# Flat storage of each weight chunk's high and low halves, in SBUF and in the kept DRAM copy, with the scheduler's cost for those transfers retuned

A Trainium2 kernel in Tile, reviewed for correctness before it was run.

## The reference

~~~python
import math
import jax, jax.numpy as jnp
from jax import lax
import numpy as np
D_MODEL = 1024
BATCH = 1
SEQ = 2048
DEPTH = 2
N_MIXERS = 2
N_GDN_LAYERS = (DEPTH + N_MIXERS - 1) // N_MIXERS
N_GLA_LAYERS = DEPTH // N_MIXERS
CHUNK = 64
CONV_K = 4
GDN_HEADS = 8
GDN_DK = 128
GDN_DV = 256
GDN_KEY = GDN_HEADS * GDN_DK
GDN_VAL = GDN_HEADS * GDN_DV
GDN_QKV = 2 * GDN_KEY + GDN_VAL
GDN_IN = GDN_QKV + GDN_VAL + 2 * GDN_HEADS
GLA_HEADS = 4
GLA_DK = 128
GLA_DV = 256
GLA_KEY = GLA_HEADS * GLA_DK
GLA_VAL = GLA_HEADS * GLA_DV
GLA_RANK = 16
GLA_GATE_NORM = 16.0
GLA_IN = 2 * GLA_KEY + 2 * GLA_VAL + GLA_RANK
DEEP_ALPHA = (2.0 * DEPTH) ** 0.25
DEEP_BETA = (8.0 * DEPTH) ** -0.25
LN_EPS = 1e-5
RMS_EPS = 1e-6
L2_EPS = 1e-6
kernel_name = "hybrid_gdn_gla_deepnorm"
def layer_norm(x, g, b):
    xf = x.astype(jnp.float32)
    mu = jnp.mean(xf, -1, keepdims=True)
    xc = xf - mu
    var = jnp.mean(xc * xc, -1, keepdims=True)
    y = xc * lax.rsqrt(var + LN_EPS) * g.astype(jnp.float32) + b.astype(jnp.float32)
    return y.astype(x.dtype)
def gated_rmsnorm(o, w, gate):
    o = o * lax.rsqrt(jnp.mean(o * o, -1, keepdims=True) + RMS_EPS)
    return o * w.astype(jnp.float32) * jax.nn.silu(gate.astype(jnp.float32))
def l2norm(t):
    return t * lax.rsqrt(jnp.sum(t * t, -1, keepdims=True) + L2_EPS)
def causal_conv_silu(x, w):
    y = lax.conv_general_dilated(
        x, w[:, None, :].astype(x.dtype), window_strides=(1,), padding=[(CONV_K - 1, 0)],
        dimension_numbers=('NWC', 'WIO', 'NWC'), feature_group_count=x.shape[-1])
    return jax.nn.silu(y)
def to_chunks(t):
    B, T, H, d = t.shape
    return t.reshape(B, T // CHUNK, CHUNK, H, d).transpose(0, 3, 1, 2, 4)
def from_scan_chunks(o):
    N, B, H, C, d = o.shape
    return o.transpose(1, 0, 3, 2, 4).reshape(B, N * C, H, d)
def gated_delta_rule(q, k, v, g, beta):
    B, T, H, dk = q.shape
    dv = v.shape[-1]
    q = to_chunks(q) * (dk ** -0.5)
    k = to_chunks(k)
    v = to_chunks(v)
    g = to_chunks(g[..., None])[..., 0]
    beta = to_chunks(beta[..., None])
    gc = jnp.cumsum(g, axis=-1)
    causal = jnp.tril(jnp.ones((CHUNK, CHUNK), bool))
    strict = jnp.tril(jnp.ones((CHUNK, CHUNK), bool), -1)
    diff = gc[..., :, None] - gc[..., None, :]
    decay = jnp.where(causal, jnp.exp(jnp.where(causal, diff, 0.0)), 0.0)
    kb = k * beta
    A = jnp.where(strict, jnp.einsum('bhncd,bhnsd->bhncs', kb, k) * decay, 0.0)
    eye = jnp.eye(CHUNK, dtype=A.dtype)
    rhs = jnp.concatenate([v * beta, kb * jnp.exp(gc)[..., None]], axis=-1)
    uw = lax.linalg.triangular_solve(A + eye, rhs, left_side=True, lower=True, unit_diagonal=True)
    u, w = uw[..., :dv], uw[..., dv:]
    qk = jnp.einsum('bhncd,bhnsd->bhncs', q, k) * decay
    q_dec = q * jnp.exp(gc)[..., None]
    k_dec = k * jnp.exp(gc[..., -1:] - gc)[..., None]
    g_last = jnp.exp(gc[..., -1])
    def step(S, inp):
        qk_n, qd_n, w_n, u_n, kd_n, gl_n = inp
        v_new = u_n - jnp.einsum('bhcd,bhde->bhce', w_n, S)
        o = jnp.einsum('bhcd,bhde->bhce', qd_n, S) + jnp.einsum('bhcs,bhse->bhce', qk_n, v_new)
        S = S * gl_n[..., None, None] + jnp.einsum('bhcd,bhce->bhde', kd_n, v_new)
        return S, o
    xs = tuple(jnp.moveaxis(a, 2, 0) for a in (qk, q_dec, w, u, k_dec, g_last))
    S0 = jnp.zeros((B, H, dk, dv), jnp.float32)
    _, o = lax.scan(step, S0, xs)
    return from_scan_chunks(o)
def gla_chunked(q, k, v, gk):
    B, T, H, dk = q.shape
    dv = v.shape[-1]
    q = to_chunks(q) * (dk ** -0.5)
    k = to_chunks(k)
    v = to_chunks(v)
    b = jnp.cumsum(to_chunks(gk), axis=3)
    causal = jnp.tril(jnp.ones((CHUNK, CHUNK), bool))[:, :, None]
    def step(S, inp):
        q_n, k_n, v_n, b_n = inp
        diff = b_n[:, :, :, None, :] - b_n[:, :, None, :, :]
        decay = jnp.exp(jnp.where(causal, diff, -jnp.inf))
        A = jnp.einsum('bhcsd,bhsd->bhcs', q_n[:, :, :, None, :] * decay, k_n)
        o = jnp.einsum('bhcd,bhde->bhce', q_n * jnp.exp(b_n), S) + jnp.einsum('bhcs,bhse->bhce', A, v_n)
        b_last = b_n[:, :, -1]
        S = S * jnp.exp(b_last)[..., None] + jnp.einsum(
            'bhcd,bhce->bhde', k_n * jnp.exp(b_last[:, :, None, :] - b_n), v_n)
        return S, o
    xs = tuple(jnp.moveaxis(a, 2, 0) for a in (q, k, v, b))
    S0 = jnp.zeros((B, H, dk, dv), jnp.float32)
    _, o = lax.scan(step, S0, xs)
    return from_scan_chunks(o)
def gdn_mixer(x, w_in, conv_w, a_log, dt_bias, norm_w, w_out):
    B, T, _ = x.shape
    f32 = jnp.float32
    p = x @ w_in
    qkv = causal_conv_silu(p[..., :GDN_QKV], conv_w)
    rest = p[..., GDN_QKV:]
    gate = rest[..., :GDN_VAL].reshape(B, T, GDN_HEADS, GDN_DV)
    b_logit = rest[..., GDN_VAL:GDN_VAL + GDN_HEADS].astype(f32)
    a_logit = rest[..., GDN_VAL + GDN_HEADS:].astype(f32)
    q = l2norm(qkv[..., :GDN_KEY].reshape(B, T, GDN_HEADS, GDN_DK).astype(f32))
    k = l2norm(qkv[..., GDN_KEY:2 * GDN_KEY].reshape(B, T, GDN_HEADS, GDN_DK).astype(f32))
    v = qkv[..., 2 * GDN_KEY:].reshape(B, T, GDN_HEADS, GDN_DV).astype(f32)
    beta = jax.nn.sigmoid(b_logit)
    g = -jnp.exp(a_log.astype(f32)) * jax.nn.softplus(a_logit + dt_bias.astype(f32))
    o = gated_delta_rule(q, k, v, g, beta)
    o = gated_rmsnorm(o, norm_w, gate)
    return o.reshape(B, T, GDN_VAL).astype(x.dtype) @ w_out
def gla_mixer(x, w_in, w_gk_up, b_gk, norm_w, w_out):
    B, T, _ = x.shape
    f32 = jnp.float32
    p = x @ w_in
    q = p[..., :GLA_KEY].reshape(B, T, GLA_HEADS, GLA_DK).astype(f32)
    k = p[..., GLA_KEY:2 * GLA_KEY].reshape(B, T, GLA_HEADS, GLA_DK).astype(f32)
    v = p[..., 2 * GLA_KEY:2 * GLA_KEY + GLA_VAL].reshape(B, T, GLA_HEADS, GLA_DV).astype(f32)
    gate = p[..., 2 * GLA_KEY + GLA_VAL:2 * GLA_KEY + 2 * GLA_VAL].reshape(B, T, GLA_HEADS, GLA_DV)
    gk_low = p[..., 2 * GLA_KEY + 2 * GLA_VAL:]
    gk_logit = (gk_low @ w_gk_up).astype(f32) + b_gk.astype(f32)
    gk = (jax.nn.log_sigmoid(gk_logit) / GLA_GATE_NORM).reshape(B, T, GLA_HEADS, GLA_DK)
    o = gla_chunked(q, k, v, gk)
    o = gated_rmsnorm(o, norm_w, gate)
    return o.reshape(B, T, GLA_VAL).astype(x.dtype) @ w_out
def setup_inputs(seed: int = 0) -> dict:
    key = jax.random.key(seed)
    ks = jax.random.split(key, 16)
    f32 = jnp.float32
    def nrm(k, shape, s):
        return jax.random.normal(k, shape, f32) * s
    NA, NB, D = N_GDN_LAYERS, N_GLA_LAYERS, D_MODEL
    x = nrm(ks[0], (BATCH, SEQ, D), 1.0)
    gdn_col = jnp.concatenate([jnp.ones((2 * GDN_KEY,), f32), jnp.full((GDN_VAL,), DEEP_BETA, f32),
                               jnp.ones((GDN_VAL + 2 * GDN_HEADS,), f32)])
    gdn_w_in = nrm(ks[1], (NA, D, GDN_IN), D ** -0.5) * gdn_col
    gdn_conv_w = nrm(ks[2], (NA, CONV_K, GDN_QKV), CONV_K ** -0.5)
    gdn_a_log = jnp.log(jax.random.uniform(ks[3], (NA, GDN_HEADS), f32, 1.0, 16.0))
    dt = jnp.exp(jax.random.uniform(ks[4], (NA, GDN_HEADS), f32, math.log(1e-3), math.log(1e-1)))
    gdn_dt_bias = dt + jnp.log(-jnp.expm1(-dt))
    gdn_norm_w = 1.0 + nrm(ks[5], (NA, GDN_DV), 0.02)
    gdn_w_out = nrm(ks[6], (NA, GDN_VAL, D), (GDN_VAL ** -0.5) * DEEP_BETA)
    gla_col = jnp.concatenate([jnp.ones((2 * GLA_KEY,), f32), jnp.full((GLA_VAL,), DEEP_BETA, f32),
                               jnp.ones((GLA_VAL + GLA_RANK,), f32)])
    gla_w_in = nrm(ks[7], (NB, D, GLA_IN), D ** -0.5) * gla_col
    gla_w_gk_up = nrm(ks[8], (NB, GLA_RANK, GLA_KEY), GLA_RANK ** -0.5)
    gla_b_gk = nrm(ks[9], (NB, GLA_KEY), 0.1)
    gla_norm_w = 1.0 + nrm(ks[10], (NB, GLA_DV), 0.02)
    gla_w_out = nrm(ks[11], (NB, GLA_VAL, D), (GLA_VAL ** -0.5) * DEEP_BETA)
    ln_g = 1.0 + nrm(ks[12], (DEPTH, D), 0.02)
    ln_b = nrm(ks[13], (DEPTH, D), 0.02)
    return {"x": x, "gdn_w_in": gdn_w_in, "gdn_conv_w": gdn_conv_w, "gdn_a_log": gdn_a_log,
            "gdn_dt_bias": gdn_dt_bias, "gdn_norm_w": gdn_norm_w, "gdn_w_out": gdn_w_out,
            "gla_w_in": gla_w_in, "gla_w_gk_up": gla_w_gk_up, "gla_b_gk": gla_b_gk,
            "gla_norm_w": gla_norm_w, "gla_w_out": gla_w_out, "ln_g": ln_g, "ln_b": ln_b}
def reference(x, gdn_w_in, gdn_conv_w, gdn_a_log, gdn_dt_bias, gdn_norm_w, gdn_w_out,
              gla_w_in, gla_w_gk_up, gla_b_gk, gla_norm_w, gla_w_out, ln_g, ln_b):
    for i in range(DEPTH):
        j = i // N_MIXERS
        if i % N_MIXERS == 0:
            y = gdn_mixer(x, gdn_w_in[j], gdn_conv_w[j], gdn_a_log[j], gdn_dt_bias[j],
                          gdn_norm_w[j], gdn_w_out[j])
        else:
            y = gla_mixer(x, gla_w_in[j], gla_w_gk_up[j], gla_b_gk[j], gla_norm_w[j], gla_w_out[j])
        x = layer_norm(DEEP_ALPHA * x + y, ln_g[i], ln_b[i])
    return x
_drawn_inputs = setup_inputs
def setup_inputs(seed=0):
    import zlib
    import numpy as np
    out = dict(_drawn_inputs(seed))
    spreads = {}
    factors = {'gdn_norm_w': 8.0, 'gla_b_gk': 6.168, 'gla_norm_w': 8.0}
    for name, (base, spread) in spreads.items():
        noise = np.random.default_rng([zlib.crc32(name.encode()), seed]).standard_normal(out[name].shape)
        drawn = base * np.exp(spread * noise) if base else spread * noise
        out[name] = __import__('jax').numpy.asarray(drawn.astype(out[name].dtype))
    for name, factor in factors.items():
        out[name] = (out[name] * factor).astype(out[name].dtype)
    return out
~~~

## The kernel before

This version passed the check below.

Parts that the change does not touch are left out, as marked.

~~~python
from contextlib import ExitStack
import concourse.bass as bass
import concourse.tile as tile
from concourse import mybir
from concourse._compat import with_exitstack
F32 = mybir.dt.float32
F32R = mybir.dt.float32r
I32 = mybir.dt.int32
BF16 = mybir.dt.bfloat16
AF = mybir.ActivationFunctionType
ALU = mybir.AluOpType
PSUM = bass.MemoryType.PSUM
DRAM = bass.MemoryType.DRAM
P = 128
D = 1024
KC = D // P
SEQ = 2048
TG = 512
NG = SEQ // TG
NC = TG // P
H1, H2 = 8, 4
DV = 256
QKV = 4096
ALPHA = 4.0 ** 0.25
NORM = 0.5 * DV ** 0.5 / ALPHA
Q_NORM = P * DV * 1e-6
LEVELS = (1, 2, 4, 8, 16, 32, 64)
C_ID, C_TRI, C_BLK, C_LV = 0, 1, 2, 3
N_CST = C_LV + 5
def shape_constants(np):
    i = np.arange(P)[:, None]
    j = np.arange(P)[None, :]
    c = np.zeros((P, N_CST, P), np.float32)
    c[:, C_ID] = i == j
    c[:, C_TRI] = i <= j
    c[:, C_BLK] = (i // 32) == (j // 32)
    for n, s in enumerate(LEVELS[:5]):
        c[:, C_LV + n] = (i // (2 * s) == j // (2 * s)) & (i % (2 * s) < s) & (j % (2 * s) >= s)
    return c.reshape(P, N_CST * P)
class Tracked:
    __slots__ = ("tag", "slots", "slot", "seen", "left", "psum", "at", "rank", "given")
    def __init__(self, tag, slots, psum, at, rank):
        self.tag, self.slots, self.psum, self.at, self.rank = tag, slots, psum, at, rank
        self.slot, self.seen, self.left, self.given = None, [], 0, None
class View:
    __slots__ = ("of", "proto", "steps")
    def __init__(self, of, proto, steps=()):
        self.of, self.proto, self.steps = of, proto, steps
    def then(self, name, *args, **kw):
        return View(self.of, getattr(self.proto, name)(*args, **kw), self.steps + ((name, args, kw),))
    def __getitem__(self, key):
        return self.then("__getitem__", key)
    def rearrange(self, pattern, **kw):
        return self.then("rearrange", pattern, **kw)
    def unsqueeze(self, at):
        return self.then("unsqueeze", at)
    def broadcast_to(self, shape):
        return self.then("broadcast_to", shape)
    def bitcast(self, dt):
        return self.then("bitcast", dt)
    @property
    def shape(self):
        return self.proto.shape
    @property
    def dtype(self):
        return self.proto.dtype
    def real(self):
        ap = self.of.slots[self.of.slot][:]
        for name, args, kw in self.steps:
            ap = getattr(ap, name)(*args, **kw)
        return ap
    def box(self):
        if self.of.psum:
            return (0, P, 0, 1 << 20)
        ap, off = self.proto.ap, self.proto.offset
        pitch = self.of.slots[0].shape[1]
        if ap[0][0] != pitch:
            return (0, P, 0, 1 << 20)
        f0 = off % pitch
        return (off // pitch, off // pitch + ap[0][1], f0, f0 + 1 + sum((n - 1) * s for s, n in ap[1:]))
class Op:
    __slots__ = ("key", "call", "name", "args", "kw", "prio", "cost", "lag", "deps", "users", "waits", "ready",
                 "views", "fresh", "start", "at", "func", "unit")
def size_of(shape):
    n = 1
    for k in shape[1:]:
        n *= k
    return n
class Recorder:
    def __init__(self):
        self.ops, self.rank, self.unit, self.tags = [], 0, 0, {}
        self.last, self.after = {}, None
    def engine(self, engine, key):
        return Recorded(self, engine, key)
    def note(self, engine, key, name, args, kw, also, behind):
        op = Op()
        op.key, op.name, op.args, op.kw, op.call = key, name, args, kw, getattr(engine, name)
        op.at = len(self.ops)
        op.prio, op.unit = (self.rank, op.at), self.unit
        views = [a for a in (*args, *kw.values()) if isinstance(a, View)]
        every = [a for a in (*args, *kw.values()) if isinstance(a, (View, bass.AP))]
        dst = every[0]
        outs = [dst] + ([kw["accum_out"]] if "accum_out" in kw else [])
        op.deps, op.users, op.views, op.fresh = {}, [], [], []
        for v in views:
            t = v.of
            write = any(v is o for o in outs)
            box = v.box()
            if t.given is None:
                t.given = op
                op.fresh.append(t)
            elif t.given is not op:
                op.deps.setdefault(t.given, True)
            keep = []
            for other, obox, owrite, okey in t.seen:
                meet = box[0] < obox[1] and obox[0] < box[1] and box[2] < obox[3] and obox[2] < box[3]
                if meet and (write or owrite or t.psum and key != okey) and other is not op:
                    order = key == okey and key in "vsgt" and (key == "t" or not owrite)
                    op.deps[other] = op.deps.get(other, True) and order
                inside = box[0] <= obox[0] and obox[1] <= box[1] and box[2] <= obox[2] and obox[3] <= box[3]
                if not (write and inside and other is not op):
                    keep.append((other, obox, owrite, okey))
            keep.append((op, box, write, key))
            t.seen = keep
            if t not in op.views:
                op.views.append(t)
                t.left += 1
        for v in behind:
            op.deps.setdefault(v.of.given, True)
        for v in also:
            v.of.given = op
            op.fresh.append(v.of)
        if key == "d":
            if self.after is not None:
                op.deps.setdefault(self.after, True)
            if isinstance(dst, View):
                self.last[dst.of.tag] = op
        self.cost(op, dst, every)
        for d in op.deps:
            d.users.append(op)
        op.waits = len(op.deps)
        op.ready = 0.0
        self.ops.append(op)
    def cost(self, op, dst, every):
        key = op.key
        n = size_of(dst.shape)
        psum = any(isinstance(a, View) and a.of.psum for a in every)
        op.func = None
        if key == "t":
            mov = size_of(every[2].shape) if op.name == "matmul" else size_of(every[1].shape)
            if op.name == "transpose":
                op.cost = 2 * dst.shape[0] / 2.4 + 4
            elif every[1].dtype == F32:
                op.cost = 2 * max(mov / 1.2 + 3, 0.85 * every[1].shape[-1] + 2)
            else:
                op.cost = mov / 2.25 + 4.5
            op.lag = 210
            op.func = op.name == "matmul" and min(dst.shape[0], every[1].shape[0]) < P
        elif key == "d":
            size = 4 * n * dst.shape[0]
            tag = dst.of.tag if isinstance(dst, View) else ""
            op.cost, op.lag = 630 if tag == "wc" or tag[:2] == "wk" else 560 if tag == "wraw" else 480, DMA_LAG + size / 170
            if tag == "Arep":
                op.cost, op.lag = 430, REP_LAG
            elif tag in ("y", "woraw"):
                op.lag = 9500
        elif key == "a":
            size = 4 * n * dst.shape[0]
            op.cost, op.lag = 340, DMA_LAG + size / 170 + (2500 if isinstance(every[1], View) and every[1].of.tag == "xraw" else 0)
        elif key == "v":
            n = max(n, max(size_of(a.shape) for a in every))
            took = (150 if psum else 160) + 1.04 * n
            if op.name in ("tensor_reduce", "copy_predicated", "tensor_tensor_scan"):
                took += 1.0 * n
            if op.name != "tensor_tensor" and any(isinstance(a, (View, bass.AP)) and size_of(a.shape) == 1
                                                  for a in every[1:]):
                took += 62 if psum or n < 512 else 85
            op.cost, op.lag = took - 80, 80 + LAG
        elif key == "s":
            took = (165 if psum else 210) + 0.833 * n
            if any(isinstance(op.kw.get(k), (View, bass.AP)) for k in ("scale", "bias")):
                took += 100 + 67 * ("scale" in op.kw and "bias" in op.kw)
            if "accum_out" in op.kw:
                took += 190
            if op.name == "activation":
                op.func = "ln" if op.args[2] == AF.Ln else None if op.args[2] in (AF.Copy, AF.Square, AF.Identity,
                                                                                 AF.Abs) else "exp"
            op.cost, op.lag = took - 95, 95 + LAG
        else:
            took = 140 + 2.8 * n if len(every) > 2 else 185 + n
            if op.args[-1] == ALU.pow:
                took = 450 + 160 * n
            op.cost, op.lag = took - 40, 40 + LAG
    def place(self):
        import heapq
        clock = dict.fromkeys("vsgtd", 0.0)
        busy = dict.fromkeys("vsgtd", 0.0)
        pending = {e: [] for e in clock}
        avail = {e: [] for e in clock}
        free = {tag: [(0.0, k) for k in range(len(slots))] for tag, slots in self.tags.items()}
        turn, parked = {}, {}
        order_of = {}
        for op in self.ops:
            for t in op.fresh:
                order_of.setdefault((t.tag, t.rank), []).append(t)
        for k in order_of:
            turn[k] = 0
        table = [None, False]
        due = [0] * (self.unit + 2)
        for op in self.ops:
            due[op.unit] += op.prio[0] == R_CHAIN
        front = 0
        def engine(op):
            return "s" if op.key == "a" else op.key
        def blocked(op):
            for t in op.fresh:
                if not free[t.tag] or order_of[t.tag, t.rank][turn[t.tag, t.rank]] is not t:
                    return t.tag
            return None
        def offer(op):
            tag = "unit" if op.fresh and op.unit > front + HORIZON else blocked(op)
            if tag is not None:
                parked.setdefault(tag, []).append(op)
                return
            ready = op.ready
            for t in op.fresh:
                ready = max(ready, min(free[t.tag])[0])
            heapq.heappush(pending[engine(op)], (ready, op.prio, op.at))
        def wake(tag):
            for op in sorted(parked.pop(tag, []), key=lambda o: o.prio):
                offer(op)
        for op in self.ops:
            if not op.waits:
                offer(op)
        placed = []
        while len(placed) < len(self.ops):
            best = None
            for e in clock:
                while pending[e] and pending[e][0][0] <= clock[e]:
                    r, prio, at = heapq.heappop(pending[e])
                    heapq.heappush(avail[e], (prio, at))
                s = clock[e] if avail[e] else pending[e][0][0] if pending[e] else None
                if s is not None and (best is None or s < best[0]):
                    best = s, e
            if best is None:
                self.stuck(parked, free, order_of, turn)
                raise AssertionError("no instruction can go")
            now, e = best
            while pending[e] and pending[e][0][0] <= now:
                r, prio, at = heapq.heappop(pending[e])
                heapq.heappush(avail[e], (prio, at))
            op = self.ops[heapq.heappop(avail[e])[1]]
            if blocked(op) is not None:
                clock[e] = now
                offer(op)
                continue
            late = max([0.0] + [min(free[t.tag])[0] for t in op.fresh])
            if late > now:
                heapq.heappush(pending[e], (late, op.prio, op.at))
                continue
            woken = set()
            due[op.unit] -= op.prio[0] == R_CHAIN
            while front < self.unit and not due[front]:
                front += 1
                woken.add("unit")
            for t in op.fresh:
                slot = min(free[t.tag])
                free[t.tag].remove(slot)
                t.slot = slot[1]
                turn[t.tag, t.rank] += 1
                if turn[t.tag, t.rank] == len(order_of[t.tag, t.rank]):
                    order_of[t.tag, t.rank].append(None)
                woken.add(t.tag)
            cost = op.cost
            if e == "t":
                if op.func != table[1]:
                    table[1], cost = op.func, cost + (110 if op.func else 190)
            elif op.func is not None and op.func != table[0]:
                table[0], cost = op.func, cost + 1280
            op.start = now
            clock[e] = now + cost
            busy[e] += cost
            end = now + cost + op.lag
            placed.append(op)
            for u in op.users:
                u.ready = max(u.ready, now + cost if u.deps[op] else end - LAG + DRAIN if u.key == op.key == "v" else
                              end + (100 if u.key == "t" else 0) + SLACK)
                u.waits -= 1
                if not u.waits:
                    offer(u)
            for t in op.views:
                t.left -= 1
                t.seen = max(t.seen, end) if isinstance(t.seen, float) else end
                if not t.left:
                    free[t.tag].append((t.seen, t.slot))
                    woken.add(t.tag)
            for tag in woken:
                wake(tag)
        self.clock, self.busy = clock, busy
        return placed
    def stuck(self, parked, free, order_of, turn):
        for tag, ops in parked.items():
            if tag == "unit":
                continue
            print(tag, "free", free[tag], "first parked", [(o.at, o.name, o.key, o.prio[0], [t.tag for t in o.fresh]) for o in ops[:2]])
            live = [(t.at, t.rank, t.left) for k, ts in order_of.items() if k[0] == tag for t in ts if t is not None and t.slot is not None and t.left]
            nxt = {k[1]: ts[turn[k]].at if turn[k] < len(ts) and ts[turn[k]] else None for k, ts in order_of.items() if k[0] == tag}
            print("   live", live, "next", nxt)
    def emit(self, tc):
        if INSPECT:
            INSPECT(self)
        def real(a):
            return a.real() if isinstance(a, View) else a
        for op in self.place():
            tc.keep_in_program_order(op.call(*[real(a) for a in op.args], **{k: real(a) for k, a in op.kw.items()}))
class Recorded:
    def __init__(self, recorder, engine, key):
        self.recorder, self.engine, self.key = recorder, engine, key
    def __getattr__(self, name):
        def call(*args, also=(), behind=(), **kw):
            key = "a" if self.key == "s" and name == "dma_start" else self.key
            self.recorder.note(self.engine, key, name, args, kw, also, behind)
        return call
LAG, DRAIN = 60, 35
DMA_LAG, REP_LAG, SLACK = 3500, 7000, 100
INSPECT = None
@with_exitstack
def trunk(ctx, tc, x, xT, w_in1, conv, a_log, dt_bias, nw1, w_out1, w_in2, gk_up, gk_b, nw2, w_out2,
          ln_g, ln_b, consts, out, phases=None):
    nc = tc.nc
    rec = Recorder()
    v, s, g = (rec.engine(e, k) for e, k in ((nc.vector, "v"), (nc.scalar, "s"), (nc.gpsimd, "g")))
    pe, sync, acts = rec.engine(nc.tensor, "t"), rec.engine(nc.sync, "d"), s
    def pool(name, bufs=1, space=None):
        kw = {} if space is None else {"space": space}
        return ctx.enter_context(tc.tile_pool(name=name, bufs=bufs, **kw))
    sb = pool("sb")
    ps = pool("ps", space=PSUM)
    dr = pool("dr", space=DRAM)
    count = [0]
    def T(tag, shape, bufs=1, dt=F32, p=None):
        p = p or sb
        count[0] += 1
        shape, n = list(shape), size_of(shape)
        if p is dr:
            tag = f"{tag}_{count[0]}"
        if tag not in rec.tags:
            rec.tags[tag] = [p.tile([shape[0], n], dt, tag=f"{tag}_{k}", name=f"{tag}_{k}") for k in range(bufs)]
        slots = rec.tags[tag]
        t = View(Tracked(tag, slots, p is ps, count[0], rec.rank), slots[0][:])
        if len(shape) == 3:
            t = t.rearrange("p (a b) -> p a b", a=shape[1])
        elif len(shape) == 4:
            t = t.rearrange("p (a b c) -> p a b c", a=shape[1], b=shape[2])
        return t
    def PS(tag, shape):
        t = T("ps" + tag, [P, 512], PS_BUFS[tag], p=ps)
        n = 1
        for k in shape[1:]:
            n *= k
        a = t[:shape[0], :n]
        if len(shape) == 3:
            a = a.rearrange("p (a b) -> p a b", a=shape[1])
        return a
    def bc(ap, at, n):
        sh = list(ap.shape)
        return ap.unsqueeze(at).broadcast_to(sh[:at] + [n] + sh[at:])
    cst = T("cst", [P, N_CST, P])
    def C(k):
        return cst[:, k, :]
    ident = C(C_ID)
    id32 = T("id32", [P, 32])
    taps = T("taps", [P, 32, 4])
    nalog, dtb = T("nalog", [P, H1]), T("dtb", [P, H1])
    nws = [T(f"nw{k}", [P, 2]) for k in range(2)]
    gkb = T("gkb", [P, H2])
    mhalf = T("mhalf", [P, NC])
    ones = T("ones", [P, P], dt=F32R)
    up = T("up", [80, 512], dt=F32R)
    halo = T("halo", [P, 32, 3])
    S1 = [T(f"S1_{h}", [P, DV]) for h in range(H1)]
    S2 = [T(f"S2_{h}", [P, DV]) for h in range(H2)]
    def warm_up():
        t = T("th", [P, 512], 2)
        v.memset(t[:], 0.0)
        d = PS("g", [P, 512])
        for _ in range(N_WARM):
            mm(d[:, :256], t[:, :P], t[:, :256])
    def setup():
        sync.dma_start(nalog[:], a_log.unsqueeze(0).broadcast_to([P, H1]))
        sync.dma_start(dtb[:], dt_bias.unsqueeze(0).broadcast_to([P, H1]))
        sync.dma_start(cst[:].rearrange("p a b -> p (a b)"), consts)
        sync.dma_start(nws[0][:], nw1)
        v.tensor_scalar(nws[0][:], nws[0][:], NORM, None, ALU.mult)
        s.activation(nalog[:], nalog[:], AF.Exp)
        v.tensor_scalar(nalog[:], nalog[:], -1.0, None, ALU.mult)
        v.memset(mhalf[:], -0.5)
        t = T("th", [P, 512], 2)
        v.memset(t[:, :P], 1.0)
        s.copy(ones[:], t[:, :P])
        v.tensor_reduce(id32[:], ident.rearrange("p (a b) -> p b a", b=32), mybir.AxisListType.X, ALU.add)
        for t in S1 + S2:
            v.memset(t[:], 0.0)
    def setup_gla():
        sync.dma_start(nws[1][:], nw2)
        v.tensor_scalar(nws[1][:], nws[1][:], NORM, None, ALU.mult)
        sync.dma_start(gkb[:], gk_b)
        raw = T("th", [P, 512], 2)
        v.memset(raw[:], 0.0)
        for r0 in (0, 32, 64):
            sync.dma_start(raw[r0:r0 + 16, :], gk_up)
        s.copy(up[:], raw[:80, :])
        v.tensor_tensor(up[64:80, :], raw[64:80, :], up[64:80, :].bitcast(F32), ALU.subtract)
    def rsqrt(y, a, eps):
        if eps:
            g.tensor_scalar(y, a, eps, None, ALU.add)
        g.tensor_tensor(y, y if eps else a, mhalf[:, :y.shape[1]], ALU.pow)
    def small(tag, n, bufs=2):
        return T(tag, [P, n], bufs)
    def split(hi, lo, src, eng=None):
        s.copy(hi, src)
        (eng or v).tensor_tensor(lo, src, hi.bitcast(F32), ALU.subtract)
    def mm(dst, l, r, start=True, stop=True):
        pe.matmul(dst, l, r, start=start, stop=stop)
    def mm3(dst, lh, ll, rh, rl, first, last):
        mm(dst, lh, rh, first, False)
        mm(dst, lh, rl, False, False)
        mm(dst, ll, rh, False, last)
    def transposes(dst, src_of, n, w=P, also=()):
        for i in range(n):
            pe.transpose(dst[:, i, :], src_of(i), cst[:w, C_ID, :w], also=() if i else also)
    kept, kept_wo = {}, {}
    def chunk(spec):
        w, cols, kc, key = spec
        keep = rec.unit >= N_UNKEPT
        wc = T("wc", [P, 2, 272], W_BUFS, F32R)
        n = sum(2 * cn if pair else cn for c0, cn, pair in cols)
        if key in kept:
            sync.dma_start(wc[:, :, :n].bitcast(F32), kept[key][:])
            return wc
        raw = T("wraw", [P, 272], RAW_BUFS)
        rows = w[kc * P:(kc + 1) * P]
        n = 0
        for c0, cn, pair in cols:
            if pair:
                sync.dma_start(raw[:, :2 * cn].rearrange("p (a b) -> p a b", a=2),
                               rows[:, :2 * pair].rearrange("p (a b) -> p a b", a=2)[:, :, c0:c0 + cn], also=(wc,))
                n = 2 * cn
            else:
                sync.dma_start(raw[:, n:n + cn], rows[:, c0:c0 + cn], also=(wc,) if n == 0 else ())
                n += cn
        split(wc[:, 0, :n], wc[:, 1, :n], raw[:, :n], g)
        if keep:
            kept[key] = T("wk", [P, 2, n], p=dr)
            sync.dma_start(kept[key][:], wc[:, :, :n].bitcast(F32))
        return wc
    def load_wo(spec, parts=None):
        w_out, nw, h, e = spec
        key = spec[0].tensor.name, h, e
        if parts:
            wo = []
            for j in range(2):
                hl = [T(tag, [P, TG], KC, F32R) for tag in parts]
                for i in range(2):
                    sync.dma_start(hl[i][:].bitcast(F32), kept_wo[key][:, j, i, :])
                wo.append((hl[0][:], hl[1][:]))
            return wo
        t = T("wo", [P, 2, 2, 512], WO_BUFS, F32R)
        if key in kept_wo:
            sync.dma_start(t[:].bitcast(F32), kept_wo[key][:])
        else:
            for j in range(2):
                rec.rank, rec.after = R_GEMM, None if rec.unit else rec.last["wraw"]
                raw = T("woraw", [P, 512], WO_RAW_BUFS)
                r0 = h * DV + j * P
                sync.dma_start(raw[:], w_out[r0:r0 + P, e * 512:(e + 1) * 512], also=(t,) if j == 0 else ())
                rec.rank, rec.after = R_OUT, None
                s.activation(t[:, j, 0, :], raw[:], AF.Copy, scale=nw[:, j:j + 1])
                v.scalar_tensor_tensor(t[:, j, 1, :], raw[:], nw[:, j:j + 1], t[:, j, 0, :].bitcast(F32),
                                       ALU.mult, ALU.subtract)
            kept_wo[key] = T("wok", [P, 2, 2, 512], p=dr)
            sync.dma_start(kept_wo[key][:], t[:].bitcast(F32))
        return [(t[:, j, 0, :], t[:, j, 1, :]) for j in range(2)]
    def gemm(u, specs, group, lags, done):
        if len(lags) > 2 and specs[0][3] in kept:
            for a in range(0, len(lags), 2):
                passes(u, specs, group, {a: 0, a + 1: LAGS_C[1]}, done)
        else:
            passes(u, specs, group, dict(enumerate(lags)), done)
    def passes(u, specs, group, lags, done):
        xs = u.G["x"]
        d, chunks = {}, {}
        for i in range(KC + max(lags.values())):
            for a, lag in lags.items():
                kc = i - lag
                if not 0 <= kc < KC:
                    continue
                if kc == 0:
                    d[a] = PS("g", [P, 512])
                if lag == 0:
                    if len(xs[0]) == kc:
                        load_x(u, kc)
                    chunks[kc] = chunk(specs[kc])
                wc = chunks[kc]
                group(d[a], a, kc, xs[0][kc], xs[1][kc], wc[:, 0], wc[:, 1])
                if kc == KC - 1:
                    done(d[a], a)
    def by_channel(d, m, kc, xh, xl, wh, wl):
        c = slice(m * P, (m + 1) * P)
        mm3(d, wh[:, c], wl[:, c], xh[:], xl[:], kc == 0, kc == KC - 1)
    def by_token(width):
        def f(d, n, kc, xh, xl, wh, wl):
            c = slice(n * P, (n + 1) * P)
            mm3(d[:, :width], xh[:, c], xl[:, c], wh[:, :width], wl[:, :width], kc == 0, kc == KC - 1)
        return f
    x2 = [[T(f"x2_{gi}_{n}", [P, D], p=dr) for n in range(NC)] for gi in range(NG)]
    x2T = [T(f"x2T_{gi}", [P, KC, TG], p=dr) for gi in range(NG)]
    def load_x(u, kc):
        raw = T("xraw", [P, TG], X_RAW_BUFS)
        hi, lo = T("xh", [P, TG], KC, F32R), T("xl", [P, TG], KC, F32R)
        sync.dma_start(raw[:], x2T[u.gi][:, kc, :] if u.kind else xT[kc * P:(kc + 1) * P, u.t0:u.t0 + TG])
        split(hi[:], lo[:], raw[:])
        u.G["x"][0].append(hi)
        u.G["x"][1].append(lo)
    def load_y(src):
        ys = []
        for n in range(NC):
            y = T("y", [P, D], NC)
            sync.dma_start(y[:], src(n))
            ys.append(y)
        return ys
    def flat(t):
        return t.rearrange("p a b -> p (a b)")
    class Unit:
        def __init__(self, at, kind, gi, h):
            self.at, self.kind, self.gi, self.h = at, kind, gi, h
            self.t0 = gi * TG
            self.first, self.last = h == 0, h == (H1, H2)[kind] - 1
            self.by_tok = kind == 0 and self.first or at + 1 == len(units)
        def w_specs(self):
            h = self.h
            if self.kind == 0:
                gate = [(QKV + h * DV, DV, 0)] + ([(QKV + H1 * DV, 2 * H1, 0)] if self.first else [])
                kq = [(h * P, P, 1024)]
                val = [(2048 + h * DV, DV, 0)]
                w = w_in1
            else:
                gate = [(2048 + h * DV, DV, 0)]
                kq = [(h * P, P, 512)]
                val = [(1024 + h * DV, DV, 0)] + ([(3072, 16, 0)] if self.first else [])
                w = w_in2
            return {name: [(w, c, kc, (self.kind, h, name, kc)) for kc in range(KC)] for name, c in (("kq", kq), ("val", val), ("gate", gate))}
        def wo_specs(self):
            return [((w_out1, w_out2)[self.kind], nws[self.kind], self.h, e) for e in range(2)]
    units = [(kind, gi, h) for kind, gi in phases or PHASES for h in range((H1, H2)[kind])]
    units = [Unit(at, *u) for at, u in enumerate(units)]
    group = {}
    for u in units:
        u.G = group.setdefault((u.kind, u.gi), {"x": ([], [])})
    def gemms(u):
        rec.rank = R_GEMM
        if u.at == 0:
            warm_up()
            rec.rank = R_SETUP
            sync.dma_start(taps[:].rearrange("p a b -> p (a b)"), conv)
            v.tensor_scalar(taps[:], taps[:], 0.5, None, ALU.mult)
            v.memset(halo[:], 0.0)
            rec.rank = R_GEMM
        if u.at == 1:
            rec.rank = R_SETUP
            setup_gla()
            rec.rank = R_GEMM
        specs = u.w_specs()
        if u.first:
            u.G["low"] = T("ba", [P, NC, 16])
        def gate():
            if u.by_tok:
                u.sg = T("sg", [P, NC, DV], 2)
            else:
                u.sg = T("sg", [P, 2, TG], 2)
            def done(d, n):
                w = DV if u.by_tok else TG
                t = T("th", [P, 512], 2)
                s.activation(t[:, :w], d[:, :w], AF.Tanh, scale=0.5)
                if u.by_tok and u.first:
                    s.copy(u.G["low"][:, n, :], d[:, DV:DV + 16])
                v.scalar_tensor_tensor(u.sg[:, n, :], t[:, :w], 1.0, d[:, :w], ALU.add, ALU.mult)
            if u.by_tok:
                gemm(u, specs["gate"], by_token(DV + 16 if u.first else DV), LAGS_T, done)
            else:
                gemm(u, specs["gate"], by_channel, LAGS_C, done)
        def kq_done(d, m):
            kq = flat(u.kq[:, 1 - m])
            if u.kind == 0:
                acc = short_conv(d, (u.h, 8 + u.h)[m])
                t = T("th", [P, 512], 2)
                s.activation(t[:], acc[:], AF.Tanh)
                v.scalar_tensor_tensor(kq, t[:], 1.0, acc[:], ALU.add, ALU.mult)
            else:
                s.activation(kq, d, AF.Copy, scale=(float(P) ** -0.5, 1.0)[m])
        av = [None, None]
        def val_done(d, m):
            if u.kind == 0:
                av[m] = short_conv(d, 16 + 2 * u.h + m)
            else:
                s.copy(u.vt[:, m, :], d[:, :DV])
                if u.first:
                    s.copy(u.G["low"][:, m, :], d[:, DV:DV + 16])
        u.vt = T("vt", [P, NC, DV], 2)
        if u.kind == 1 and u.first:
# ... lines 611 to 630 left out
        elif not u.first:
            gemm(u, specs["val"], by_token(DV), LAGS_T, val_done)
        if u.kind == 1 or not u.first:
            gate()
    def short_conv(d, blk):
# ... lines 636 to 644 left out
    def gdn_logits(G, gi):
# ... lines 646 to 685 left out
        s.copy(row, dT)
        rows = T(f"gcT_{gi}", [H1 * NC, P], p=dr)
        acts.dma_start(rows[:], row)
        G.update(beta=beta, ngc=ngc, gdec=gl, eg=eg, rows=rows)
# ... lines 690 to 695 left out
    def gdn_prep(u):
# ... lines 697 to 737 left out
        A = D1
# ... lines 739 to 741 left out
        for r0 in range(0, P, 32):
            r = slice(r0, r0 + 32)
            s.copy(own[r].rearrange("p (n j) -> p n j", n=NC), A[r, :, r])
        late, early = (T(f"{k}_{u.at}", [P, 32 // m * NC], p=dr) for m, k in ((1, "blk"), (2, "blkq")))
        acts.dma_start(late[:], own[:])
        acts.dma_start(early[:].rearrange("p (n j) -> p n j", n=NC), own[:].rearrange("p (n j) -> p n j", n=NC)[:, :, :16])
        R = T("Arep", [P, 3 * 16 * 16 * NC])
        n = 16 * 32 * NC
        for part, rows, c in ((late, slice(16, 32), slice(0, n)), (early, slice(0, 16), slice(n, 3 * n // 2))):
            for b in range(4):
                sync.dma_start(R[b * 32:(b + 1) * 32, c],
                               part[b * 32 + rows.start:b * 32 + rows.stop, :].rearrange("s n -> (s n)").unsqueeze(0)
                               .broadcast_to([32, c.stop - c.start]))
# ... lines 755 to 785 left out
    def gla_prep(u):
# ... lines 787 to 827 left out
        def scaled(lv):
# ... lines 829 to 831 left out
            E = T("D1", [P, TG], 2)
# ... lines 833 to 842 left out
        E = scaled(1)
        for lv, half in list(enumerate(LEVELS))[1:]:
# ... lines 845 to 855 left out
            E = nxt
# ... lines 857 to 976 left out
    def outs(u):
        rec.rank = R_OUT
        if u.first:
            rec.rank, rec.after = R_GEMM, None if u.at else rec.last["wraw"]
            u.G["y"] = load_y((lambda n: x[u.t0 + n * P:u.t0 + (n + 1) * P, :]) if u.kind == 0
                              else (lambda n: x2[u.gi][n][:]))
# ... lines 983 to 1025 left out
    def load_gb(u, which):
        gb = {}
        for e in which:
            for k, src in enumerate((ln_g, ln_b)):
                t = T("xraw", [P, TG], X_RAW_BUFS) if e and u.at + 1 == len(units) else T("woraw", [P, TG], WO_RAW_BUFS)
                sync.dma_start(t[:], src[u.kind:u.kind + 1, e * 512:(e + 1) * 512].broadcast_to([P, 512]))
                gb[e, k] = t
        return gb
# ... lines 1034 to 1041 left out
    def layer_norm(u, n, y, e, mv, rs, gb):
# ... lines 1043 to 1045 left out
        v.scalar_tensor_tensor(y[:, c], y[:, c], rs[:], gb[e, 1][:], ALU.mult, ALU.add)
        sync.dma_start(dst[:, c], y[:, c])
    for u in units:
        rec.unit = u.at
# ... lines 1050 to 1054 left out
PS_BUFS = {"g": 3, "c": 3, "h": 1, "o": 1}
W_BUFS, RAW_BUFS, X_RAW_BUFS = 9, 6, 4
WO_BUFS, WO_RAW_BUFS = 2, 2
LN_BUFS = 4
N_WARM = 5
N_UNKEPT = 2
R_CHAIN, R_PREP, R_EARLY, R_OUT, R_GEMM, R_LN, R_SETUP = range(7)
HORIZON = 2
LAGS_C = (0, 3)
LAGS_T = (0, 3, 8, 11)
PHASES = [(0, 0), (0, 1), (1, 0), (0, 2), (1, 1), (0, 3), (1, 2), (1, 3)]
# ... lines 1066 to 1086 left out
def kernel(**inputs):
# ... lines 1088 to 1092 left out
    for name, a in host_layout(np, inputs).items():
        arrays[f"in_{name}"] = a
        args[name] = nc.dram_tensor(f"in_{name}", a.shape, mybir.dt.from_np(a.dtype), kind="ExternalInput").ap()
    args["out"] = nc.dram_tensor("out_0", (SEQ, D), F32, kind="ExternalOutput").ap()
# ... lines 1097 to 1101 left out
~~~

## The change

Each weight chunk keeps its rounded high half and its residual low half in one `wc` tile. The change packs the halves back to back at the chunk's real width `n`, so that saving to and reloading from the kept DRAM copy is one contiguous run per partition rather than two. Matmul code still sees a `[P, 2, n]` view. The modelled issue cost of these transfers drops from 630 to 600 to match the cheaper descriptors.

~~~diff
--- before.py
+++ after.py
@@ -158,9 +158,9 @@
             op.func = op.name == "matmul" and min(dst.shape[0], every[1].shape[0]) < P
         elif key == "d":
             size = 4 * n * dst.shape[0]
             tag = dst.of.tag if isinstance(dst, View) else ""
-            op.cost, op.lag = 630 if tag == "wc" or tag[:2] == "wk" else 560 if tag == "wraw" else 480, DMA_LAG + size / 170
+            op.cost, op.lag = 600 if tag == "wc" or tag[:2] == "wk" else 560 if tag == "wraw" else 480, DMA_LAG + size / 170
             if tag == "Arep":
                 op.cost, op.lag = 430, REP_LAG
             elif tag in ("y", "woraw"):
                 op.lag = 9500
@@ -432,12 +432,13 @@
     kept, kept_wo = {}, {}
     def chunk(spec):
         w, cols, kc, key = spec
         keep = rec.unit >= N_UNKEPT
-        wc = T("wc", [P, 2, 272], W_BUFS, F32R)
         n = sum(2 * cn if pair else cn for c0, cn, pair in cols)
+        both = T("wc", [P, 544], W_BUFS, F32R)[:, :2 * n]
+        wc = both.rearrange("p (a n) -> p a n", a=2)
         if key in kept:
-            sync.dma_start(wc[:, :, :n].bitcast(F32), kept[key][:])
+            sync.dma_start(both.bitcast(F32), kept[key][:])
             return wc
         raw = T("wraw", [P, 272], RAW_BUFS)
         rows = w[kc * P:(kc + 1) * P]
         n = 0
@@ -450,10 +451,10 @@
                 sync.dma_start(raw[:, n:n + cn], rows[:, c0:c0 + cn], also=(wc,) if n == 0 else ())
                 n += cn
         split(wc[:, 0, :n], wc[:, 1, :n], raw[:, :n], g)
         if keep:
-            kept[key] = T("wk", [P, 2, n], p=dr)
-            sync.dma_start(kept[key][:], wc[:, :, :n].bitcast(F32))
+            kept[key] = T("wk", [P, 2 * n], p=dr)
+            sync.dma_start(kept[key][:], both.bitcast(F32))
         return wc
     def load_wo(spec, parts=None):
         w_out, nw, h, e = spec
         key = spec[0].tensor.name, h, e
~~~

## The check

The check is the build for the chip, then a run in the instruction-level simulator with its race detector on. The run must end, and the outputs must be finite and agree with the reference within bounds. The ways it can end:

A. it passes
B. a data race: two accesses to the same memory (SBUF, PSUM or DRAM) that nothing orders, a PSUM bank conflict among them
C. a semaphore race: a wait that different increments can meet, or an increment or clear that is not ordered with a wait and can change what the wait sees
D. deadlock or hang: instructions wait on each other for ever, whether the build finds the cycle, the simulator stops, or the run times out
E. NaN or inf turns up in an output or on the way
F. wrong values: finite, but they differ from the reference by more than the check allows
G. a read of memory that was never written or still holds another tile's data, or an access out of bounds
H. the build refuses the kernel: no space, an operand or instruction that the hardware rules do not allow, or a check of the builder such as low-precision accumulation
I. the chip stops the program with an error

## The review, before the run

**Layout of `wc`.** `T("wc", [P, 544], ...)` makes the same slots as `[P, 2, 272]` did, since `T` flattens every shape to `[shape[0], size_of(shape)]`. SBUF use and `W_BUFS` are unchanged. The view is `both.rearrange("p (a n) -> p a n", a=2)` over `[:, :2 * n]`. For n = 256 the high half is columns 0..255 and the low half 256..511. For n = 272 they are 0..271 and 272..543, the whole slot. The partition step stays 544 in dim 0 and the later step is 256 or 272 inside the row, so no partition is reached through a later dim.

**Width against users.** `wc[:, 0]` now has width `n` rather than 272, so every reader must stay within `n`. The `kq` chunks have a pair of 128, n = 256, and `by_channel` slices `m * P:(m + 1) * P` with m at most 1. A `gate` chunk has n = 272 only where `self.first` holds in kind 0, which is where `by_token(DV + 16 if u.first else DV)` asks for 272. The last unit takes `by_tok` with h = 3, asks for 256 and has 256. Kind-1 `val` has 272 when first. The call for that case is in omitted lines, but `val_done` reads `DV:DV + 16` there, and a wider request would already have gone past the 272 columns of the old view before the change.

**Value of `n`.** It is now computed before the views. The loading branch resets it to 0 and counts up again. The pair case ends at `2 * cn` and the others at the sum, both equal to the first value. `split`, `T("wk", [P, 2 * n], p=dr)` and the store therefore agree with `both`.

**Kept DRAM copy.** Store and reload both use `both.bitcast(F32)` against a `[P, 2 * n]` tile, so the shapes match at 512 or 544. The key is `(kind, h, name, kc)`, which fixes n, so a reload cannot meet another width. The bytes have the same order as the earlier `[P, 2, n]` copy. The F32R tile is still written by DMA through an F32 view, as before.

**Dependency tracking.** `both` and `wc` are different `View` objects with the same `of`, so `also=(wc,)`, `given` and `left` act on one `Tracked`. `box()` still finds `ap[0][0] == 544`. It gives 0..256 and 256..512 for the two halves at n = 256, and 0..512 for a reload or store. Reads of either half overlap the load, and the store overlaps both split writes. `real()` replays slice, rearrange and index in order on the chosen slot. The DRAM write and a later unit's read meet on the `wk` tile, and Tile places the semaphores.

**Slot reuse.** A `wc` slot returns to `free` only when `t.left` reaches zero, after the matmuls and any store. The two-pass route in `gemm` calls `chunk` again and takes a fresh tile each time. No slot count changed.

**PSUM and numerics.** Accumulation order in `mm3` and the eight PSUM banks are untouched. The operands hold identical values, so results should be the same. The low half starts at byte 1024 instead of 1088 when n = 256; both are 4-byte aligned.

**Least trusted place.** The 630 to 600 change moves modelled times, so `place()` may emit a different order. A different order could in principle reach `raise AssertionError("no instruction can go")`, or expose a dependency edge the recorder missed. The first needs a cycle over the tag slots. The tags taken by chunks, `wc` and `wraw`, are reserved together at the raw load, the per-rank `turn` order is kept, and `HORIZON` is unchanged. Against the second, the new boxes above are exact. Every emitted order is a topological order passed through `tc.keep_in_program_order`, so engines cannot wait in a circle. A 5 percent change in one DMA class makes either outcome unlikely.

Chances: A 93%, B 1%, C 0.5%, D 1.5%, E 0.5%, F 1%, G 1%, H 1.3%, I 0.2%.

Forecast: A

## The result

The version passed the check. It also gave the right result on a Trainium2 chip.

## Which parts matter

Each of these was run through the same check:

- the change without its part at lines 162 to 162 (from `op.cost, op.lag = 630 if tag == "wc" or tag[:2] == "wk" else 560 if ta`) of the kernel before: passed the check
- the change without its part at lines 454 to 455 (from `kept[key] = T("wk", [P, 2, n], p=dr)`) of the kernel before: passed the check

## Why

The change moves bytes inside a tile and retunes a modelled time. Five places could have gone wrong.

**Halves and their pitch.** `wc = both.rearrange("p (a n) -> p a n", a=2)` is taken over `[:, :2 * n]`, so split, matmuls, store and reload share one pitch. At n = 256 the low half is columns 256..511; at n = 272 it is 272..543, the end of the slot. The slip to fear is a reload into `both` while readers keep the old `[P, 2, 272]` view. A reload at n = 256 fills 0..511, but the low half would then be read from 272..527: shifted by 16 columns, with 512..527 never written by that load. This slip is not run.

**Slot width.** `T` builds slots once per tag, behind `if tag not in rec.tags:`, at the first caller's width. The request stays at 544 columns whatever n is, so a 272-wide chunk fits whichever chunk came first. Asking for `[P, 2 * n]` instead would have tied the slots to the first n; 512-column slots could not hold a 544-column chunk. This is also not run.

**The kept copy.** The key `(self.kind, h, name, kc)` fixes n, so one stored copy has one width. Reloads do occur: `keep` holds from unit 2, so if `gemms(u)` is recorded under `rec.unit = u.at` (lines 1050 to 1054 are left out), heads 2 to 7 of group (0, 0), units 2 to 7, are stored and read back in group (0, 1), units 10 to 15. The run without the part at lines 454 to 455 decides how much the DRAM shape matters. There the store goes from the new `wc` view to a `[P, 2, n]` tile, and the reload fills the flat `both` from that tile. It passed. The element order is the same in both forms, and the check accepted the differing shapes. The flat declaration is therefore not what keeps the values right.

**Ordering.** `both` and `wc` are two `View` objects with one `of`, so their accesses land in the same `t.seen`. The pitch is 544 and dim 0 still steps by it, so `box()` is exact: 0..256 and 256..512 for the halves, 0..512 for a store or reload at n = 256. The store therefore depends on both writes of `split`, and a matmul on a reloaded half depends on the reload. `also=(wc,)` reserves the slot through `v.of`, which the new views leave alone. A slot returns only at `if not t.left:`. Had `both` and `wc` come from two `T` calls, they would have been two tiles, and a reload would have filled one while the matmuls read the other; not run.

**The cost, 630 to 600.** This number enters only the modelled times of `place()`, so it can alter the emitted order and, through `min(free[t.tag])`, the slot a tile gets, but not the recorded edges. An instruction is offered only once `waits` is zero, so each order respects the recorded dependencies. The run without the cost change passed, and so did the full version.

**Not settled.** No run shows whether the two costs emit different orders, so passing with both does not prove the edges complete. Lines 611 to 630 are left out, so the width asked of the first kind-1 `val` chunk rests on the pass. Nothing shown gives timings, so any gain from longer runs is unmeasured.

## On a chip

Here the question is answered for one case: the result states that this version also gave the right result on a Trainium2 chip. What stays open is real DMA timing on other runs, since the Trainium skill's page "DMA: Bandwidth & Descriptors" says that only the full completion count shows that data has landed; that the emitted waits cover this rests on the code and these passes. Nothing shown gives the speed.

## The review in hindsight

The forecast of A was right. The deciding step was that `both` and `wc` "are different `View` objects with the same `of`", joined to the computed boxes, 0..256, 256..512 and 0..512. That closed the ordering of split, store, reload and matmul in one place. The width count, 256 or 272 against each reader's slice, closed the layout for the calls that are shown.

Two steps were right but did not lead with their strongest ground. The kept copy was cleared first because "the shapes match at 512 or 544". The run with the old `[P, 2, n]` tile and store left in passed with unlike shapes in the reload; the identical element order was the stronger argument, and the review gave it two sentences later.

The cost change was closed partly by size: "A 5 percent change in one DMA class makes either outcome unlikely." A small cost change can still swap two ready instructions. The firmer ground was already in the same paragraph: `place()` offers an instruction only after its dependencies, and slots of one tag go out in `turn` order within each rank.

## What to carry to other kernels

When a padded layout is packed to its real width, check that every writer, reader, store and reload derives the pitch from the same view, and work out the last column for each width in use. Where a pool fixes slot size at the first request, keep the request at the largest width and slice the result. If a dependency tracker works from boxes, confirm that the old and new views name one tracked tile and give exact boxes. A retuned scheduling cost can change the order, and the slots that tiles get, so judge it by the dependency edges and the rules for handing out slots, not by how small the number is.
